# A change to a kernel

A Trainium2 kernel in raw Bass. Each change is traced through the code before it is run; then its result is given, and at the end why.

## The inputs

From the reference program:

~~~python
D_MODEL = 1024
BATCH = 1
SEQ = 256
DEPTH = 1
HEAD_DIM = 64
A_HEADS = 8
DIL_PATTERNS = ((128, 1), (512, 4), (2048, 16))
DIL_BLOCK = 128
B_HEADS = 8
B_KV_HEADS = 2
B_GROUP = B_HEADS // B_KV_HEADS
CMP_LEN = 32
CMP_STRIDE = 16
CMP_HIDDEN = 128
SEL_BLOCK = 64
SEL_TOPN = 16
SEL_Q_CHUNK = 64
CMP_OVERLAP = (1.0, 2.0, 2.0, 2.0, 1.0)
WIN_LEN = 512
WIN_BLOCK = 128
N_BRANCH = 3
REL_BUCKETS = 32
REL_MAX_DIST = 2048
N_HEADS_TOTAL = A_HEADS + B_HEADS
FFN_HIDDEN = ((-(-8 * D_MODEL // 3)) + 255) // 256 * 256
RMS_EPS = 1e-6
A_WIDTH = A_HEADS * HEAD_DIM
B_WIDTH = B_HEADS * HEAD_DIM
KV_WIDTH = B_KV_HEADS * HEAD_DIM
GATE_WIDTH = B_HEADS * N_BRANCH
IN_SPLITS = (A_WIDTH, A_WIDTH, A_WIDTH, B_WIDTH, KV_WIDTH, KV_WIDTH, KV_WIDTH, KV_WIDTH, KV_WIDTH, KV_WIDTH, GATE_WIDTH)
IN_WIDTH = sum(IN_SPLITS)
SCALE = HEAD_DIM ** -0.5
DEPTH_2 = 2
GRID_W = 64
CTX_LEN = 256
ATT_HEADS = 8
ATT_HEAD_DIM = 64
ATT_QK_DIM = ATT_HEADS * 2 * ATT_HEAD_DIM
Q_BLOCK = 128
def setup_inputs(seed=0):
    out = dict(first_inputs(seed))
    for name, value in second_inputs(seed + 1).items():
        if name != "x":
            out[name + "_2"] = value
    return out
def setup_inputs(seed=0):
    import zlib
    import numpy as np
    out = dict(_drawn_inputs(seed))
    spreads = {}
    factors = {'norm1_g': 6.628,
     'rel_bias': 3.438,
     'cmp_k_b1': 8.0,
     'cmp_v_b1': 8.0,
     'norm2_g': 3.781,
     'norm_f_g': 2.703,
     'norm_mix_g_2': 3.022,
     'conv_b_2': 8.0,
     'ssd_d_2': 8.0,
     'ssd_norm_g_2': 5.019,
     'lambda_q1_2': 3.237,
     'lambda_k1_2': 8.0,
     'lambda_q2_2': 6.235,
     'lambda_k2_2': 7.09,
     'attn_subln_g_2': 6.591}
    for name, (base, spread) in spreads.items():
        noise = np.random.default_rng([zlib.crc32(name.encode()), seed]).standard_normal(out[name].shape)
        drawn = base * np.exp(spread * noise) if base else spread * noise
        out[name] = jnp.asarray(drawn.astype(out[name].dtype))
    for name, factor in factors.items():
        out[name] = (out[name] * factor).astype(out[name].dtype)
    return out
~~~

## The kernel

This version passes the check below. Parts that the changes do not touch are left out, as marked.

~~~python
import math
from contextlib import ExitStack
import numpy as np
import concourse.bass as bass
from concourse import mybir
S = 256
T = 512
D = 1024
P = 128
KC = D // P
HD = 64
NEG = -1.0e30
EPS = 1e-6
# ... lines 14 to 16 left out
NG = 8
DI = 2048
# ... lines 19 to 26 left out
SLOTS = 10
# ... lines 28 to 34 stand in the diff
    "c": (0, 96), "cctx": (0, 104), "subln0": (0, 112), "subln1": (0, 113), "kb1": (0, 114), "vb1": (0, 115),
# ... lines 36 to 38 left out
PARAM_SIZE = [116, 96, 96, 96, 96, 96]
# ... lines 40 to 46 stand in the diff
GAP = {"wout1": (0, 0), "down1": (0, 6), "wout20": (0, 10), "f20": (1, 6), "wout21": (1, 10)}
# ... lines 48 to 61 left out
LAST_OF = {"A0k": "A0q", "A1k": "A1q", "A2k": "A2q", "A3k": "A3q", "B01b": "B01a", "B23b": "B23a", "Bkb": "Bka", "Bvb": "Bva"}
# ... lines 63 to 73 left out
def constants():
    c = np.zeros((P, C_END), np.float32)
    p = np.arange(P)
    c[:, C_ID:C_ID + P] = np.eye(P)
# ... lines 78 to 96 stand in the diff
    times = (dist <= 128).astype(int) + (dist % 4 == 0) + (dist % 16 == 0)
    dilated = np.where((dist >= 0) & (times > 0), np.log(np.maximum(times, 1)), NEG)
# ... lines 99 to 101 left out
def span(at, n):
    return slice(at, at + n)
# ... lines 104 to 110 left out
    def col(key, w, at, n=P, k0=0, k1=KC):
# ... lines 112 to 117 left out
            tiles.append((("ada", l, u, j), [(None, w[:, 2 * j:2 * j + 2, 512 * u:512 * u + 512])]))
    def pair(where, at):
        if at in where:
            l, u = where[at]
            ada(l, u)
            ada(l, u + 1)
# ... lines 124 to 126 left out
        elif x in ("c0", "c1"):
            two(x, w1, 2048 + 64 * int(x[1]), 2176 + 64 * int(x[1]))
        elif x in ("B01a", "B01b", "B23a", "B23b"):
            r = {"B01a": 0, "B01b": 1, "B23a": 2, "B23b": 3}[x]
            two(x, w1, 1536 + 64 * r, 1792 + 64 * r)
        elif x in ("Bka", "Bkb", "Bva", "Bvb"):
# ... lines 133 to 139 left out
            tiles.append((("wout1", i, t), [((0, 4, 0, P), wo[:, 0:4, at:at + P])] +
                          [((4, 4, 0, P, 64 * g), half[g][:, :, at:at + P]) for g in range(2)]))
# ... lines 142 to 190 left out
def build(nc, a, out):
# ... lines 192 to 205 left out
    with ctx:
        def sb(name, shape):
            return ctx.enter_context(nc.sbuf_tensor(name, shape, fp32))
# ... lines 209 to 211 left out
        xnT = sb("xnT", [P, KC, T])
        W = sb("W", [P, SLOTS, KC, P])
        BIG = sb("BIG", [P, 16384])
        TMP = sb("TMP", [P, 13000])
        cst = sb("cst", [P, C_END])
# ... lines 217 to 223 stand in the diff
        diag = sb("diag", [P, 4, P])
        r1b = sb("r1b", [P, S])
        PSA = ctx.enter_context(nc.psum_tensor("ps", [P, 8, 512], fp32))
        PS = [PSA[:, b, :] for b in range(8)]
# ... lines 228 to 230 left out
        ones = cst[:, C_ONE:C_ONE + P]
        def carve(region, *shapes):
            at, views = 0, []
            for shape in shapes:
                n = int(np.prod(shape))
                v = region[:, at:at + n]
                if len(shape) > 1:
                    names = "abcd"[:len(shape)]
                    v = v.rearrange(f"p ({' '.join(names)}) -> p {' '.join(names)}",
                                    **{x: k for x, k in zip(names[1:], shape[1:])})
                views.append(v)
                at += n
            assert at <= region.shape[1], (at, region.shape)
            return views
# ... lines 245 to 256 left out
        csb, ec, zs = carve(BIG[:, 8192:], (4, 2, 4, P), (4, 4, P), (2, 2, T))
        hid2, = carve(BIG, (FFC, T))
# ... lines 259 to 266 stand in the diff
        ogt, = carve(TMP[:, 1536:], (2, D))
# ... lines 268 to 275 left out
        x_sq, x_ms, x_rt, x_sc, x_t = (sem(f"x_{n}") for n in ("squares", "mean", "root", "scaled", "transposed"))
# ... lines 277 to 281 left out
        n_sq, n_acc, n_col, n_rt, n_ms, n_dg, n_bc, n_x, n_sh = (
            sem(f"norm_{x}") for x in ("squares", "summed", "columns", "root", "second_mean", "diagonal", "spread",
# ... lines 284 to 286 left out
        u_sc, u_mx, u_ex, u_pn, u_tp, u_pt, u_pv, u_out = (
            {k: sem(f"{k}_{x}") for k in ("att",)}
            for x in ("scores", "max", "exp", "prob", "probT", "probTs", "value", "kept_out"))
        kept = {k: sem(f"{k}_kept") for k in ("att",)}
# ... lines 291 to 299 stand in the diff
                 "below", "mexp", "mready", "eexp", "ec", "ychunk", "y1", "ysq", "acc")
        ssd = {(l, x): sem(f"ssd{l}_{x}") for l in range(2) for x in names}
        csb_in = [sem(f"cs_broadcast{ch}") for ch in range(4)]
        out_t, out_d = sem("out_transposed"), sem("out_stored")
        g_before, at = {}, 0
        for ph, n in GEMMS.items():
# ... lines 306 to 325 left out
        def begin(eng, ph):
            eng.wait_ge(phase_done, BARRIERS[ph])
        def end(eng):
            eng.drain()
            eng.sem_inc(phase_done, 1)
# ... lines 331 to 334 left out
        def made(eng, key):
            n = number[key]
            eng.wait_ge(slot_used[n % SLOTS], n // SLOTS + 1)
        def flat(v):
            return v.rearrange("p a b -> p (a b)")
# ... lines 340 to 371 left out
        def _(pool):
# ... lines 373 to 429 left out
            for l in range(2):
# ... lines 431 to 433 left out
                order = YORDER[l]
# ... lines 435 to 440 stand in the diff
                        R("mexp", 2 * (n_ch * (g - 1) + i) + 2)
# ... lines 442 to 448 left out
                for g in range(NG):
                    for i, ch in enumerate(order):
                        for k, (place, d, _) in enumerate(parts):
                            if place == i:
# ... lines 453 to 455 left out
                                nc.gpsimd.tensor_tensor(e, e, xs[:, 3, ch * P:(ch + 1) * P].unsqueeze(1)
# ... lines 457 to 462 stand in the diff
                            continue
                        R("ysq", 2 * g + t + 1)
                        if 2 * g + t > 1:
# ... lines 466 to 483 stand in the diff
            eps = small[:, 58:59]
            root = small[:, 32:36]
            def rooted(ph, n, l=None, which=0):
# ... lines 487 to 498 left out
                if ph == "down1":
                    A(root[:, 0:2], stat[:, 0:2], ACT.Sqrt, scale=1.0 / D, bias=eps).then_inc(n_rt, 1)
                    act.wait_ge(n_ms, 1)
                    A(root[:, 0:2], root[:, 2:4], ACT.Sqrt, bias=eps).then_inc(n_rt, 1)
# ... lines 503 to 510 stand in the diff
                        for m, lo, hi in segments(T if ph == "down1" else n):
                            last = A(xnT[:, c, lo:hi], xnT[:, c, lo:hi], ACT.Identity,
# ... lines 513 to 519 stand in the diff
            act.dma_start(cst[:, P:C_END], a["const"][:, P:C_END]).then_inc(in_c, 16)
# ... lines 521 to 523 left out
            for t in range(2):
                act.wait_ge(x_ms, t + 1)
                A(small[:, 50 + t:51 + t], small[:, 50 + t:51 + t], ACT.Sqrt).then_inc(x_rt, 1)
            act.wait_ge(g1_t, 1)
            copy(prmT[:, 0, 0:8], PS[6][:, 0:8]).then_inc(g1_e, 1)
            act.wait_ge(g1_e, 1)
            act.wait_ge(x_t, 2)
            for c in range(4, 8):
                A(xnT[:, c, 0:S], PS[c // 2][:, (c % 2) * S:(c % 2) * S + S], ACT.Copy,
                  scale=prmT[:, 0, c:c + 1]).then_inc(x_e[1], 1)
            def keep(x):
                act.wait_ge(p_done, ends.index(x) + 1)
                b = PS[on_bank(x)]
                if x[0] == "A" and x[2] == "k":
                    i = int(x[1])
                    if i >= 2:
                        act.wait_ge(s_sc, max(s for s, u in enumerate(STEPS) if u[0] == f"A{i - 2}") + 1)
                    last = copy(flat(qkA[:, i % 2, :, :]), b)
                elif x[0] == "A":
                    i = int(x[1])
                    if i >= 2:
                        act.wait_ge(s_pv, values_until(max(s for s, u in enumerate(STEPS) if u[0] == f"A{i - 2}")))
                    last = copy(flat(vA[:, i % 2, :, :]), b[:, 0:S])
                elif x in ("B01b", "B23b"):
                    last = copy(flat(qB[:, span(2 * (x == "B23b"), 2), :]), b)
                elif x == "Bkb":
                    last = copy(flat(kB), b)
                elif x == "Bvb":
                    last = copy(vB.rearrange("p b t c -> p (b t c)"), b)
                elif x == "Bg":
                    last = A(flat(gate1), b[:, 0:48], ACT.Sigmoid)
                elif x == "mlp":
                    kb, vb = (prmT[:, 0, span(PARAM_ROWS[n][1], 1)] for n in ("kb1", "vb1"))
                    A(flat(hidk), b[:, 0:30], ACT.Gelu_apprx_tanh, bias=kb)
                    act.wait_ge(set_z, 1)
                    last = A(hidv[:, :, :, 0:15], PS[5][:, 0:30].rearrange("p (g n) -> p g n", g=2).unsqueeze(2)
                             .to_broadcast([P, 2, 4, 15]), ACT.Gelu_apprx_tanh, bias=vb)
                elif x == "cmp":
                    copy(kcmp[:, :], b[:, 0:15])
                    last = copy(flat(vcmp), b[:, 32:32 + P])
                elif x[0] == "h":
                    last = copy(hT[:, int(x[1]), :], b)
                elif x == "par0":
                    last = copy(prmT[:, 0, 8:PARAM_SIZE[0]], b[:, 8:PARAM_SIZE[0]])
                elif x == "pos":
                    last = copy(posT[:, :], b[:, 0:32])
                else:
                    g = int(x[3])
                    last = copy(prmT[:, g, 0:PARAM_SIZE[g]], b[:, 0:PARAM_SIZE[g]])
                last.then_inc(p_kept, 1)
# ... lines 574 to 591 left out
            for s in range(len(STEPS) + 1):
# ... lines 593 to 605 left out
                if s >= 1:
                    turned(s - 1)
# ... lines 608 to 614 stand in the diff
            A(small[:, 12:16], small[:, 8:12], ACT.Exp).then_inc(set_s, 1)
            end(act)
# ... lines 617 to 627 left out
            for l in range(2):
# ... lines 629 to 655 left out
                def decays(g, i):
# ... lines 657 to 670 left out
                    for k, (place, d, _) in enumerate(parts):
                        if place == i:
# ... lines 673 to 675 left out
                            A(ec[:, n % 4, :, :], csb[:, ch, d, :, :], ACT.Exp).then_inc(ssd[l, "eexp"], 1)
                def finish(g):
                    for t in range(2):
                        R("y1", 2 * g + t + 1)
                        if g:
                            R("acc", 2 * g - 1)
# ... lines 682 to 687 stand in the diff
                center(0, 1)
                act.wait_ge(dt_pe, 6 * l + 2)
                copy(flat(tabs[:, 0, :, :]), PS[5][:, 0:256]).then_inc(dt_act, 1)
                act.wait_ge(dt_pe, 6 * l + 3)
                copy(flat(tot), PS[6][:, 0:256]).then_inc(dt_act, 1)
                center(0, 2)
                act.wait_ge(dt_pe, 6 * l + 6)
                A(flat(tabs[:, 3, :, :]), PS[3][:, 0:256], ACT.Exp).then_inc(dt_act, 1)
# ... lines 696 to 703 left out
                for g in range(NG):
                    more = g < NG - 1
# ... lines 706 to 708 left out
                    copy(btm[:, :], PS[6][:, :]).then_inc(ssd[l, "btm"], 1)
# ... lines 710 to 712 left out
                    for t in range(2):
                        A(yz[:, 2 * g + t, 0:n_tok], xs[:, t, 0:n_tok], ACT.Copy,
                          scale=dcol[:, l, span(2 * g + t, 1)]).then_inc(ssd[l, "skip"], 1)
# ... lines 716 to 724 stand in the diff
                        for t in range(4):
                            activated(g + 1, t)
# ... lines 727 to 749 stand in the diff
                    if s >= 2:
                        act.wait_ge(u_pv["att"], 32 * l + s - 1)
                    copy(PTa[:, s % 2, 0:nk], PS[6][:, 0:nk]).then_inc(u_pt["att"], 1)
                def squares_of(s):
                    h, qt = us[s][0:2]
                    act.wait_ge(u_out["att"], 32 * l + s + 1)
# ... lines 756 to 763 stand in the diff
                    if s >= 2:
                        act.wait_ge(u_tp["att"], 32 * l + s - 1)
                    for c in range(2):
                        A(Pa[:, s % 2, c, 0:nk], PS[b + c][:, 0:nk], ACT.Exp, bias=cola[:, s % 4, c:c + 1],
                          accum_out=cola[:, s % 4, 2 + c:3 + c]).then_inc(u_ex["att"], 1)
# ... lines 769 to 781 left out
                squares_of(len(us) - 2)
# ... lines 783 to 788 stand in the diff
                        if i >= 2:
                            act.wait_ge(m_free, 8 * l + i - 1)
                        A(mg[:, i % 2, n, 0:n_tok], PS[4 + 2 * (i % 2) + n][:, 0:n_tok], ACT.Sigmoid).then_inc(m_sig, 1)
# ... lines 792 to 805 left out
        def _(pe):
            mm = nc.tensor.matmul
            def tile(key):
                n = number[key]
                pe.wait_ge(slot_full[n % SLOTS], full_at[n])
                return W[:, n % SLOTS, :, :]
            def give(last, key):
                last.then_inc(slot_used[number[key] % SLOTS], 1)
# ... lines 814 to 824 left out
            def token_major(key, dst, tiles, width):
                w = tile(key)
                for t in range(tiles):
                    for c in range(KC):
                        last = mm(dst(t), xnT[:, c, t * P:(t + 1) * P], w[:, c, 0:width],
                                  start=c == 0, stop=c == KC - 1)
# ... lines 831 to 838 stand in the diff
                    w = wide_slot(number["ada", l, u, j] % SLOTS)
# ... lines 840 to 859 stand in the diff
                one = cst[:, C_ONE:C_ONE + 1]
# ... lines 861 to 1035 left out
            def dense(ph, times, keys_of, dst, rhs, chunks=KC, ready=None, following=None, gapped=None):
                b = g_before[ph]
                n = len(keys_of(0))
                for i in range(times):
                    for t, keys in enumerate(keys_of(i)):
# ... lines 1041 to 1053 stand in the diff
            dense("wout1", 2, single("wout1"), lambda t: PS[4 + t][:, 0:S], lambda k: mix1[:, k, :])
            gap("wout1", 4, S)
            dense("ffn1", FC1 // 2, single("ffn1"), lambda t: PS[4 + t][:, 0:S], x1, ready=scaled("wout1"),
                  gapped="wout1")
# ... lines 1058 to 1060 left out
            for l in range(2):
                nt = wide(l)
# ... lines 1063 to 1108 left out
                def outputs(g, i):
# ... lines 1110 to 1118 left out
                    for pair in range(2):
# ... lines 1120 to 1125 left out
                        for n, term in enumerate(terms):
                            for half, (lhs, rhs) in enumerate(term):
# ... lines 1128 to 1139 stand in the diff
                    last = nc.tensor.transpose(PS[5][:, 64 * ch:64 * ch + 64], xb[0:64, ch * P:(ch + 1) * P], ident[0:64, 0:64])
# ... lines 1141 to 1157 left out
                mm(PS[3][:, 0:256], ones, flat(tot), start=True, stop=True).then_inc(dt_pe, 1)
# ... lines 1159 to 1162 left out
                for g in range(NG):
                    more = g < NG - 1
# ... lines 1165 to 1232 stand in the diff
                        last = mm(PS[2 * (s % 2) + c][:, 0:nk], qk[64 * c:64 * c + 64, h % 2, 0, qt * P:(qt + 1) * P],
                                  qk[64 * c:64 * c + 64, h % 2, 1, k0:k0 + nk], start=True, stop=True)
                    last.then_inc(u_sc["att"], 1)
                def turn(s):
                    nk = us[s][3]
# ... lines 1238 to 1243 stand in the diff
                def values(s):
                    h, qt, k0, nk = us[s]
                    pe.wait_ge(u_pt["att"], 32 * l + s + 1)
                    if qt == 0:
                        pe.wait_ge(kept["att"], 24 * l + 3 * h + 3)
                    if s:
# ... lines 1250 to 1259 stand in the diff
                        ahead = pieces(h + 1) if h < 7 else iter(())
                    scores(s)
                    for _ in range(many):
                        next(ahead, None)
                    if s:
# ... lines 1265 to 1270 stand in the diff
                        next(ahead, None)
                turn(len(us) - 1)
                values(len(us) - 1)
                def gates(i):
                    for n, t in enumerate(("ga", "gs")):
                        if i >= 2:
# ... lines 1277 to 1283 stand in the diff
                        product([("merge", l, i, t)], PS[4 + 2 * (i % 2) + n][:, 0:nt], xn)
                def normed(qt):
                    pe.wait_ge(o_nm, 4 * l + qt + 1)
                    for half in range(2):
                        if qt >= 2:
                            pe.wait_ge(o_kept, 8 * l + 2 * (qt - 2) + half + 1)
# ... lines 1290 to 1311 left out
                def from_merge(k):
                    pe.wait_ge(m_free, 8 * l + k + 1)
                for t in range(4):
# ... lines 1315 to 1326 stand in the diff
                def transposed(c):
# ... lines 1328 to 1340 left out
        def _(dve):
            V = nc.vector
            def prm(name, n=1, k=0):
# ... lines 1344 to 1353 stand in the diff
                dve.drain()
# ... lines 1355 to 1363 left out
            root, inverse = small[:, 32:36], small[:, 36:40]
# ... lines 1365 to 1585 left out
            for l in range(2):
# ... lines 1587 to 1652 left out
                def masked(g, i):
# ... lines 1654 to 1660 left out
                    dve.drain()
# ... lines 1662 to 1667 stand in the diff
                V.tensor_copy(r(csr), PS[7][0:64, :]).then_inc(dt_dve, 4)
# ... lines 1669 to 1678 left out
                for g in range(NG):
                    more = g < NG - 1
# ... lines 1681 to 1713 left out
                    if l == 0:
# ... lines 1715 to 1720 stand in the diff
                        R("ychunk", n_ch * (g + 1))
# ... lines 1722 to 1724 left out
                    for t in range(2):
# ... lines 1726 to 1754 stand in the diff
                    V.tensor_reduce(c[:, 0:2], PSA[:, 2 * (s % 2):2 * (s % 2) + 2, 0:nk], AX.X, ALU.max, negate=True)\
# ... lines 1756 to 1762 left out
                                           op0=ALU.mult, op1=ALU.mult)
# ... lines 1764 to 1769 stand in the diff
                        out_of(s - 1)
                out_of(len(us) - 1)
                dve.wait_ge(o_sq, 32 * l + len(us))
                V.tensor_scalar(oss[:, 0:nq, :], oss[:, 0:nq, :], 1.0 / P, EPS, ALU.mult, ALU.add).then_inc(o_ms, 1)
                dve.wait_ge(o_rt, l + 1)
                V.reciprocal(oss[:, 0:nq, :], oss[:, 0:nq, :])
                dve.drain()
                for qt in range(nq):
                    V.tensor_tensor(otm[:, qt, :, :], otm[:, qt, :, :], oss[:, qt, :].unsqueeze(2).to_broadcast([P, 8, P]),
                                    ALU.mult).then_inc(o_nm, 1)
                for qt in range(nq):
                    for half in range(2):
                        dve.wait_ge(o_tr, 8 * l + 2 * qt + half + 1)
# ... lines 1783 to 1788 stand in the diff
                    made(dve, ("merge", l, i, "so1"))
                    V.tensor_tensor(mg[:, i % 2, 0, 0:nt], mg[:, i % 2, 0, 0:nt], PS[2 * (i % 2)][:, 0:nt], ALU.mult)
                    dve.drain()
                    V.tensor_tensor(mg[:, i % 2, 1, 0:nt], mg[:, i % 2, 1, 0:nt], PS[2 * (i % 2) + 1][:, 0:nt], ALU.mult)\
                        .then_inc(m_done, 1)
                    dve.drain()
                    V.tensor_tensor(mT[:, i, 0:nt], mg[:, i % 2, 0, 0:nt], mg[:, i % 2, 1, 0:nt],
                                    ALU.add).then_inc(m_free, 1)
# ... lines 1797 to 1837 left out
~~~

## The check

Each version is built for the chip and then run in the instruction-level simulator with its race detector on. The run must end, and the outputs must be finite and agree with the reference within bounds. A version can fail by a data race, a semaphore race, a deadlock, NaN or inf, wrong values, a read of memory that it has not written, or a refusal by the build. The simulator fills memory that was never written with NaN and refuses most reads of bytes that still belong to an earlier tile. The race detector takes semaphore waits and drains, with what follows from them, as order. Queue order serves between TensorE's matmuls and transposes, except in the row-tile case below; on another engine it does not order a compute instruction's write after an earlier compute instruction's read, whatever the distance. It also counts as data races, when nothing orders them, two engines on one PSUM bank and 32-partition quadrant, reads included; two matmuls from different row tiles of one tiling mode into one bank and quadrant; and two Pool instructions in which different Q7 cores both read or both write the same 16 partitions, the cores being counted from each operand's start partition. A wait on an engine's compute instruction covers its earlier compute instructions. Most reads of SBUF or PSUM bytes last written under another tensor's name are refused, padding included.

## Change 1, to the kernel above

~~~diff
--- before.py
+++ after.py
@@ -28,7 +28,7 @@
 LINE = 383
 C_ID, C_UP, C_LO, C_ONE, C_PERM = 0, 128, 256, 384, 512
 C_COS, C_SIN, C_CMP, C_SEL = 640, 896, 1152, 1182
-C_END = 1184
+C_END = 1186
 PARAM_ROWS = {
     "norm1_g": (0, 0), "norm2_g": (0, 8), "norm_f_g": (0, 16), "mix0": (0, 24), "mix1": (0, 32),
     "mlp0": (0, 40), "mlp1": (0, 48), "final": (0, 56), "ssdg0": (0, 64), "ssdg1": (0, 80),
@@ -40,7 +40,7 @@
 GEMMS = {"wout1": 8, "ffn1": 2 * FC1, "down1": 8}
 for _l in range(2):
     GEMMS |= {f"wout2{_l}": 8, f"f1{_l}": 32, f"f2{_l}": 8}
-BARRIERS = {"wout1": 3, "att0": 6, "att1": 9}
+BARRIERS = {"wout1": 3}
 NORMS = {"wout1": 0, "down1": 1, "wout20": 2, "f20": 3, "wout21": 4, "f21": 5}
 MID = {("ffn1", 5): (0, 2), ("down1", 1): (0, 4), ("wout20", 0): (0, 8), ("f10", 2): (1, 0), ("f10", 5): (1, 2),
        ("f20", 1): (1, 4), ("wout21", 0): (1, 8)}
@@ -78,19 +78,15 @@
     c[:, C_UP:C_UP + P] = p[:, None] <= p[None]
     c[:, C_LO:C_LO + P] = p[:, None] >= p[None]
     c[:, C_ONE:C_ONE + P] = 1.0
-    for o in range(0, P, 64):
-        for r in range(32):
-            c[o + 32 + r, C_PERM + o + r] = -1.0
-            c[o + r, C_PERM + o + 32 + r] = 1.0
     inv = np.float32(10000.0) ** (-np.arange(16, dtype=np.float32) / 16)
     t = np.arange(S)
     ang = np.concatenate([(t // 64).astype(np.float32)[:, None] * inv, (t % 64).astype(np.float32)[:, None] * inv], 1)
     c[:, C_COS:C_COS + S] = np.cos(ang).T[p % 32]
-    c[:, C_SIN:C_SIN + S] = np.sin(ang).T[p % 32]
+    c[:, C_SIN:C_SIN + S] = np.sin(ang).T[p % 32] * np.where(p % 64 < 32, 1.0, -1.0)[:, None]
     for qt in range(2):
         ends = np.arange(15) * 16 + 31
         c[:, C_CMP + 15 * qt:C_CMP + 15 * qt + 15] = np.where(ends[None] <= (p + 128 * qt)[:, None], 0.0, NEG)
-    for m in range(2):
+    for m in range(4):
         c[m::32, C_SEL + m] = 1.0
     dist = np.arange(LINE) - 127
     hot = (t5_buckets(np.maximum(dist, 0))[None] == np.arange(32)[:, None]).astype(np.float32)
@@ -217,7 +213,7 @@
         prmT = sb("prmT", [P, 6, P])
         modc = sb("modc", [P, 2, 48, 2])
         acol = sb("acol", [P, 2, KC, 2])
-        cact = sb("cact", [P, KC, 32])
+        cact = sb("cact", [P, KC, 34])
         small = sb("small", [P, 64])
         dcol = sb("dcol", [P, 2, 16])
         dall = sb("dall", [P, 2, 32])
@@ -259,8 +255,10 @@
         (tabs, ssq, xs, xc, _, xcd, cbm, btm, mt, H, ysq) = carve(
             TMP, (4, 4, 64), (T,), (4, T), (4, S), (D,), (2, 2, S), (2, 4, P), (T,), (4, 4, P), (2, 3, S), (2, T))
         dtw = carve(BIG[:, 4096:], (T,), (T,), (T,), (T,), (T,), (T,), (4, HD), (T,))
-        (qk, qkt, va, Pa, PTa, cola, otm, oss, junk) = carve(
-            TMP[:, 1536:], (2, 2, T), (2, S), (2, 4, P), (2, 2, T), (2, T), (4, 8), (4, 8, P), (4, 8), (P,))
+        qk, = carve(TMP[:, 1536:], (2, 2, T))
+        va1, cola, oss, junk = carve(TMP[:, 3584:4608], (4, P), (4, 8), (4, 8), (P,))
+        va0, qkt, Pa, PTa, otm = carve(TMP[:, 4608:], (4, P), (2, S), (2, 2, T), (2, T), (4, 8, P))
+        va = [va0, va1]
         mg, = carve(TMP[:, 1536:], (2, 2, T))
         fr, = carve(TMP[:, 1536:], (4, T))
         arow, = carve(TMP[:, 11000:], (2, T))
@@ -291,9 +289,9 @@
         ada_kept, ada_cols, ada_added = sem("ada_rows_kept"), sem("ada_columns"), sem("ada_added")
         ssd_sum, ssd_ms, ssd_rt = sem("ssd_norm_sum"), sem("ssd_norm_mean"), sem("ssd_norm_root")
         g_mid, g_free = sem("gemm_activated"), sem("gemm_free")
-        rot, rot_read, roped, o_sq, o_ms, o_rt, o_nm, o_tr, o_kept, m_sig, m_free, m_done = (
+        rot, roped, o_sq, o_ms, o_rt, o_nm, o_tr, o_kept, m_sig, m_free, m_done = (
             sem(f"att_{x}")
-            for x in ("rotated", "rotation_read", "roped", "squares", "mean", "root", "normed", "transposed", "ready",
+            for x in ("rotated", "roped", "squares", "mean", "root", "normed", "transposed", "ready",
                       "gates", "gates_free", "merged"))
         dt_pe, dt_act, dt_dve, cs_out = sem("dt_pe"), sem("dt_act"), sem("dt_dve"), sem("cs_out")
         names = ("center", "conv", "xs", "gated", "tr", "btm", "xc", "xcd", "cbm", "states", "h", "skip",
@@ -435,6 +433,15 @@
                 n_ch = len(order)
                 parts = state_parts(l)
                 R = lambda x, n: pool.wait_ge(ssd[l, x], n)
+                def rotated(h):
+                    pool.wait_ge(kept["att"], 24 * l + 3 * h + 2)
+                    if h:
+                        pool.wait_ge(roped, 8 * l + h)
+                    for src, dst in ((32, 0), (0, 32), (96, 64), (64, 96)):
+                        last = nc.gpsimd.tensor_tensor(
+                            qkt[dst:dst + 32, :, :], qk[src:src + 32, h % 2, :, 0:S],
+                            cst[src:src + 32, C_SIN:C_SIN + S].unsqueeze(1).to_broadcast([32, 2, S]), ALU.mult)
+                    last.then_inc(rot, 1)
                 def broadcast(g, i):
                     ch = order[i]
                     if g:
@@ -457,6 +464,10 @@
                                                         .to_broadcast([P, 4, P]), ALU.mult).then_inc(ssd[l, "ec"], 1)
                         if g < NG - 1:
                             broadcast(g + 1, i)
+                    if g == NG - 1:
+                        pool.drain()
+                        rotated(0)
+                        pool.drain()
                     nt = wide(l)
                     for t in range(2):
                         if g == 0 and t == 0:
@@ -466,18 +477,19 @@
                             R("acc", 2 * g + t - 1)
                         nc.gpsimd.tensor_tensor(ssq[:, 0:nt], (ysq[:, 0, 0:nt] if g == 0 else ssq[:, 0:nt]),
                                                 ysq[:, t, 0:nt], ALU.add).then_inc(ssd[l, "acc"], 1)
+                for h in range(1, 8):
+                    rotated(h)
         @block.scalar
         def _(act):
             A = nc.scalar.activation
             def copy(dst, src):
                 return A(dst, src, ACT.Copy)
-            def row_copies(l, u, which=(0, 1)):
-                for k in which:
-                    n = 12 * l + u + k
-                    made(act, ("ada", l, u + k, 3))
-                    if n >= 2:
-                        act.wait_ge(ada_cols, n - 1)
-                    copy(arow[:, n % 2, :], PS[n % 2][:, :]).then_inc(ada_kept, 1)
+            def row_copies(l, u):
+                n = 6 * l + u // 2
+                made(act, ("ada", l, u + 1, 3))
+                if n >= 2:
+                    act.wait_ge(ada_cols, n - 1)
+                copy(arow[:, n % 2, :], PS[n % 2][:, :]).then_inc(ada_kept, 1)
             def between(ph, i):
                 if (ph, i) in MID:
                     row_copies(*MID[ph, i])
@@ -503,8 +515,6 @@
                 else:
                     m = 4 if ph in ("wout1", "wout20", "f20") else 2
                     A(root[:, 0:m], stat[:, 0:m], ACT.Sqrt, scale=1.0 / D, bias=eps).then_inc(n_rt, 1)
-                if ph in GAP:
-                    row_copies(*GAP[ph], which=(0,))
                 if l is not None:
                     for c in range(KC):
                         act.wait_ge(n_x, 8 * NORMS[ph] + c + 1)
@@ -513,7 +523,7 @@
                                      bias=modc[:, l, 24 * which + c, m:m + 1])
                         last.then_inc(n_sh, 1)
                 if ph in GAP:
-                    row_copies(*GAP[ph], which=(1,))
+                    row_copies(*GAP[ph])
             act.dma_start(cst[:, C_ID:C_ID + P], a["const"][:, C_ID:C_ID + P]).then_inc(in_id, 16)
             g, r = PARAM_ROWS["norm1_g"]
             act.dma_start(rows[r:r + 8, g, :], a["norm1_g"][0].rearrange("(r p) -> r p", p=P)).then_inc(in_n1, 16)
@@ -608,7 +618,7 @@
                 fill(s, 1)
             act.drain()
             act.wait_ge(set_z, 3)
-            A(cact[:, :, 0:2], prmT[:, 0, 96:112].rearrange("p (m c) -> p c m", m=2), ACT.Silu)
+            A(cact[:, :, 2:4], prmT[:, 0, 96:112].rearrange("p (m c) -> p c m", m=2), ACT.Silu)
             act.wait_ge(in_small, 16 * 13)
             A(small[0:64, 2:4], small[0:64, 2:4], ACT.Exp)
             act.wait_ge(set_s, 1)
@@ -682,6 +692,17 @@
                         y = yz[:, 2 * g + t, 0:n_tok]
                         A(ysq[:, t, 0:n_tok], y, ACT.Square).then_inc(ssd[l, "ysq"], 1)
                         A(y, y, ACT.Copy, scale=prmT[:, 0, span(64 + 16 * l + 2 * g + t, 1)])
+                def keep(h, t):
+                    made(act, ("att", l, h, t))
+                    if t == "q":
+                        A(qk[:, h % 2, 0, 0:n_tok], PS[4 if h else 0][:, 0:n_tok], ACT.Copy, scale=HD ** -0.5).then_inc(kept["att"], 1)
+                    elif t == "k":
+                        copy(qk[:, h % 2, 1, :], PS[5 if h else 1][:, :]).then_inc(kept["att"], 1)
+                    else:
+                        if h >= 2:
+                            act.wait_ge(u_pv["att"], 32 * l + (h - 1) * nq)
+                        copy(flat(va[h % 2]), PS[4 if h else 0][:, :]).then_inc(kept["att"], 1)
+                nq = n_tok // P
                 act.wait_ge(dt_dve, 9 * l + 1)
                 A(e[0:64, :], ax[0:64, :], ACT.Exp, scale=-1.0).then_inc(dt_act, 1)
                 center(0, 0)
@@ -716,9 +737,15 @@
                     if more:
                         center(g + 1, 0)
                         center(g + 1, 1)
+                    else:
+                        R("skip", 2 * NG)
+                        keep(0, "q")
                     if l == 0:
                         decays(g, 2)
                         decays(g, 3)
+                    if not more:
+                        keep(0, "k")
+                        keep(0, "v")
                     if more:
                         center(g + 1, 2)
                         center(g + 1, 3)
@@ -727,23 +754,8 @@
                         for t in range(2):
                             gated(g + 1, t)
                     finish(g)
-                end(act)
                 name = f"att{l}"
-                nq = n_tok // P
                 us = units[name]
-                begin(act, name)
-                act.wait_ge(ssd_ms, l + 1)
-                A(ssq[:, 0:n_tok], ssq[:, 0:n_tok], ACT.Sqrt).then_inc(ssd_rt, 1)
-                def keep(h, t):
-                    made(act, ("att", l, h, t))
-                    if t == "q":
-                        A(qk[:, h % 2, 0, 0:n_tok], PS[4][:, 0:n_tok], ACT.Copy, scale=HD ** -0.5).then_inc(kept["att"], 1)
-                    elif t == "k":
-                        copy(qk[:, h % 2, 1, :], PS[5][:, :]).then_inc(kept["att"], 1)
-                    else:
-                        if h >= 2:
-                            act.wait_ge(u_pv["att"], 32 * l + (h - 1) * nq)
-                        copy(flat(va[:, h % 2, :, :]), PS[4][:, :]).then_inc(kept["att"], 1)
                 def prob_t(s):
                     nk = us[s][3]
                     act.wait_ge(u_tp["att"], 32 * l + s + 1)
@@ -756,8 +768,6 @@
                     if s:
                         act.wait_ge(o_sq, 32 * l + s)
                     A(junk[:, :], otm[:, qt, h, :], ACT.Square, accum_out=oss[:, qt, h:h + 1]).then_inc(o_sq, 1)
-                for t in "qkv":
-                    keep(0, t)
                 for s, (h, qt, k0, nk) in enumerate(us):
                     b = 2 * (s % 2)
                     act.wait_ge(u_mx["att"], 32 * l + s + 1)
@@ -783,6 +793,8 @@
                 squares_of(len(us) - 1)
                 act.wait_ge(o_ms, l + 1)
                 A(oss[:, 0:nq, :], oss[:, 0:nq, :], ACT.Sqrt).then_inc(o_rt, 1)
+                act.wait_ge(ssd_ms, l + 1)
+                A(ssq[:, 0:n_tok], ssq[:, 0:n_tok], ACT.Sqrt).then_inc(ssd_rt, 1)
                 for i in range(8):
                     for n, t in enumerate(("ga", "gs")):
                         made(act, ("merge", l, i, t))
@@ -831,8 +843,8 @@
                 give(last, key)
                 return last
             def ada_rows(l, u):
-                n = 12 * l + u
-                if n >= 2:
+                n, second = 6 * l + u // 2, u % 2
+                if n >= 2 and not second:
                     pe.wait_ge(ada_kept, n - 1)
                 for j in range(4):
                     tile(("ada", l, u, j))
@@ -840,20 +852,18 @@
                     for k in range(2):
                         c = 2 * j + k
                         g = 32 * (c % 4)
-                        last = mm(PS[n % 2][g:g + 32, :], cact[:, c, :], w[:, k, :], start=c < 4, stop=c >= 4)
+                        last = mm(PS[n % 2][g:g + 32, :], cact[:, c, span(2 - 2 * second, 32)], w[:, k, :],
+                                  start=not second and c < 4, stop=bool(second) and c >= 4)
                     give(last, ("ada", l, u, j))
             def ada_columns(l, u):
-                n = 12 * l + u
+                n = 6 * l + u // 2
                 pe.wait_ge(ada_kept, n + 1)
-                if n >= 2:
-                    pe.wait_ge(ada_added, n // 2)
+                if n:
+                    pe.wait_ge(ada_added, n)
                 for t in range(4):
-                    last = mm(PS[2][:, 8 * (n % 2) + 2 * t:8 * (n % 2) + 2 * t + 2], arow[:, n % 2, t * P:(t + 1) * P],
-                              cst[:, C_SEL:C_SEL + 2], start=True, stop=True)
+                    last = mm(PS[2][:, 4 * t:4 * t + 4], arow[:, n % 2, t * P:(t + 1) * P],
+                              cst[:, C_SEL:C_SEL + 4], start=True, stop=True)
                 last.then_inc(ada_cols, 1)
-            def pair(step, at):
-                for k in range(2):
-                    step(at[0], at[1] + k)
             def statistic(ph, m):
                 k = NORMS[ph]
                 stat = PS[6 if ph == "f21" else 3]
@@ -1041,13 +1051,14 @@
                         pe.wait_ge(g_free, b + t + 5 - 4 if i == 0 else i * n + (b + t + 5 - n))
                         product(keys, dst(t), rhs, chunks=chunks, ready=ready if i + t == 0 else None)
                         if t == 0 and (ph, i - 1) in MID:
-                            pair(ada_columns, MID[ph, i - 1])
+                            ada_columns(*MID[ph, i - 1])
                         if i == 0 and t == 1 and gapped is not None:
-                            pair(ada_columns, GAP[gapped])
+                            ada_columns(*GAP[gapped])
                         if following is not None:
                             following(i * n + t)
                     if (ph, i) in MID:
-                        pair(ada_rows, MID[ph, i])
+                        for k in range(2):
+                            ada_rows(MID[ph, i][0], MID[ph, i][1] + k)
             def single(ph):
                 return lambda i: [[(ph, i, t)] for t in range(4)]
             begin(pe, "wout1")
@@ -1128,12 +1139,46 @@
                                 last = mm(PS[2 + pair][64 * half:64 * half + 64, ch * P:(ch + 1) * P], lhs, rhs,
                                           start=n == 0, stop=n == len(terms) - 1)
                     last.then_inc(ssd[l, "ychunk"], 1)
+                def pieces(h):
+                    bq, bk = (4, 5) if h else (0, 1)
+                    w = tile(("att", l, h, "q"))
+                    if h == 0:
+                        R("gated", 2 * NG)
+                    if h == 1:
+                        R("xcd", 3 * NG)
+                        R("xc", NG)
+                    if h:
+                        pe.wait_ge(kept["att"], 24 * l + 3 * h)
+                    for c in range(KC):
+                        last = mm(PS[bq][:, 0:nt], w[:, c, :], xnT[:, c, 0:nt], start=c == 0, stop=c == KC - 1)
+                        if c in (1, 3, 5):
+                            yield
+                    give(last, ("att", l, h, "q"))
+                    yield
+                    w = tile(("att", l, h, "k"))
+                    if h:
+                        pe.wait_ge(kept["att"], 24 * l + 3 * h - 1)
+                    for c in range(KC):
+                        last = mm(PS[bk][:, :], w[:, c, :], xnT[:, c, :], start=c == 0, stop=c == KC - 1)
+                        if c in (1, 3, 5):
+                            yield
+                    give(last, ("att", l, h, "k"))
+                    yield
+                    w = tile(("att", l, h, "v"))
+                    pe.wait_ge(kept["att"], 24 * l + 3 * h + 1)
+                    for t in range(4):
+                        for c in range(KC):
+                            last = mm(PS[bq][:, t * P:(t + 1) * P], xnT[:, c, t * P:(t + 1) * P], w[:, c, :],
+                                      start=c == 0, stop=c == KC - 1)
+                        if t == 3:
+                            give(last, ("att", l, h, "v"))
+                        yield
                 xb, ax, e, den, z, w2, tot, csr = dtw
                 product([("dt", l)], PS[4][0:64, :], xa, 64, ready=shifted("f20" if l else "down1"))
                 pe.drain()
                 pe.sem_inc(dt_pe, 1)
                 front(0, 0)
-                pair(ada_columns, GAP["f20" if l else "down1"])
+                ada_columns(*GAP["f20" if l else "down1"])
                 front(0, 1)
                 pe.wait_ge(dt_dve, 9 * l + 3)
                 for ch in range(4):
@@ -1165,68 +1210,46 @@
                     turned(g)
                     if more:
                         front(g + 1, 0)
+                    else:
+                        head0 = pieces(0)
+                        for _ in range(4):
+                            next(head0)
                     states(g, 0)
                     states(g, 1)
                     if more:
                         front(g + 1, 1)
+                    else:
+                        for _ in range(2):
+                            next(head0)
                     if l == 0:
                         outputs(g, 0)
                         outputs(g, 1)
                     states(g, 2)
                     if more:
                         front(g + 1, 2)
-                    if more:
                         front(g + 1, 3)
+                    else:
+                        for _ in range(4):
+                            next(head0)
                     outputs(g, 0 if l else 2)
                     outputs(g, 1 if l else 3)
                     if more:
                         front(g + 1, 4)
                         front(g + 1, 5)
-                end(pe)
+                    else:
+                        for _ in head0:
+                            pass
                 ph = f"att{l}"
                 nq = nt // P
                 us = units[ph]
-                begin(pe, ph)
-                pe.wait_ge(ssd[l, "acc"], 2 * NG - 1)
-                mm(PS[0][:, 0:nt], ones, ssq[:, 0:nt], start=True, stop=True).then_inc(ssd_sum, 1)
-                def pieces(h):
-                    w = tile(("att", l, h, "q"))
-                    if h:
-                        pe.wait_ge(kept["att"], 24 * l + 3 * h)
-                    for c in range(KC):
-                        last = mm(PS[4][:, 0:nt], w[:, c, :], xnT[:, c, 0:nt], start=c == 0, stop=c == KC - 1)
-                        if c in (1, 3, 5):
-                            yield
-                    give(last, ("att", l, h, "q"))
-                    yield
-                    w = tile(("att", l, h, "k"))
-                    if h:
-                        pe.wait_ge(rot_read, 8 * l + h)
-                    for c in range(KC):
-                        last = mm(PS[5][:, :], w[:, c, :], xnT[:, c, :], start=c == 0, stop=c == KC - 1)
-                        if c in (1, 3, 5):
-                            yield
-                    give(last, ("att", l, h, "k"))
-                    yield
-                    w = tile(("att", l, h, "v"))
-                    pe.wait_ge(kept["att"], 24 * l + 3 * h + 1)
-                    for t in range(4):
-                        for c in range(KC):
-                            last = mm(PS[4][:, t * P:(t + 1) * P], xnT[:, c, t * P:(t + 1) * P], w[:, c, :],
-                                      start=c == 0, stop=c == KC - 1)
-                        if t == 1:
-                            pe.wait_ge(kept["att"], 24 * l + 3 * h + 2)
-                            for n in range(2):
-                                turned = mm(PS[5][:, n * S:(n + 1) * S], cst[:, C_PERM:C_PERM + P], qk[:, h % 2, n, 0:S],
-                                            start=True, stop=True)
-                            turned.then_inc(rot, 1)
-                        if t == 3:
-                            give(last, ("att", l, h, "v"))
-                        yield
                 def scores(s):
                     h, qt, k0, nk = us[s]
                     if qt == 0:
                         pe.wait_ge(roped, 8 * l + h + 1)
+                    if s == 0:
+                        pe.wait_ge(kept["att"], 24 * l + 3)
+                    elif s == 1:
+                        R("y1", 2 * NG)
                     if s >= 2:
                         pe.wait_ge(u_ex["att"], 64 * l + 2 * (s - 1))
                     for c in range(2):
@@ -1238,6 +1261,8 @@
                     pe.wait_ge(u_pn["att"], 32 * l + s + 1)
                     if s:
                         pe.wait_ge(u_pt["att"], 32 * l + s)
+                    else:
+                        pe.wait_ge(ssd_ms, l + 1)
                     for kb in range(nk // P):
                         last = nc.tensor.transpose(PS[6][:, kb * P:(kb + 1) * P], Pa[:, s % 2, 0, kb * P:(kb + 1) * P], ident)
                     last.then_inc(u_tp["att"], 1)
@@ -1250,10 +1275,8 @@
                         pe.wait_ge(u_out["att"], 32 * l + s)
                     for kb in range(nk // P):
                         last = mm(PS[7][:, qt * P:(qt + 1) * P], PTa[:, s % 2, kb * P:(kb + 1) * P],
-                                  va[:, h % 2, k0 // P + kb, :], start=kb == 0, stop=kb == nk // P - 1)
+                                  va[h % 2][:, k0 // P + kb, :], start=kb == 0, stop=kb == nk // P - 1)
                     last.then_inc(u_pv["att"], 1)
-                for _ in pieces(0):
-                    pass
                 many = 12 // (3 * nq)
                 for s, (h, qt, k0, nk) in enumerate(us):
                     if qt == 0:
@@ -1265,6 +1288,9 @@
                         turn(s - 1)
                     for _ in range(many):
                         next(ahead, None)
+                    if s == 0:
+                        R("acc", 2 * NG - 1)
+                        mm(PS[6][:, 0:nt], ones, ssq[:, 0:nt], start=True, stop=True).then_inc(ssd_sum, 1)
                     if s:
                         values(s - 1)
                     for _ in range(many):
@@ -1277,7 +1303,6 @@
                             pe.wait_ge(m_sig, 16 * l + 2 * (i - 2) + n + 1)
                         else:
                             pe.wait_ge(kept["att"], 24 * l + 24)
-                            pe.wait_ge(rot_read, 8 * l + 8)
                             if i == 1:
                                 pe.wait_ge(u_pt["att"], 32 * l + len(us))
                                 pe.wait_ge(u_out["att"], 32 * l + len(us))
@@ -1315,12 +1340,13 @@
                     pe.wait_ge(m_sig, 16 * l + 13 + t)
                     product([(f"wout2{l}", 0, t)], PS[4 + t][:, 0:nt], lambda k: mT[:, k, 0:nt],
                             ready=None if t else from_merge)
-                pair(ada_rows, MID[f"wout2{l}", 0])
+                for k in range(2):
+                    ada_rows(l, MID[f"wout2{l}", 0][1] + k)
                 for t in range(4):
                     pe.wait_ge(g_free, freed(f"wout2{l}", t))
                     product([(f"wout2{l}", 1, t)], PS[4 + t][:, 0:nt], lambda k: mT[:, k, 0:nt])
                     if t == 0:
-                        pair(ada_columns, MID[f"wout2{l}", 0])
+                        ada_columns(*MID[f"wout2{l}", 0])
                 gap(f"wout2{l}", nt // P, nt)
                 dense(f"f1{l}", 8, single(f"f1{l}"), lambda t: PS[4 + t][:, 0:nt], xn, ready=shifted(f"wout2{l}"),
                       gapped=f"wout2{l}")
@@ -1344,10 +1370,11 @@
                 g, r = PARAM_ROWS[name]
                 return prmT[:, g, r + k:r + k + n]
             def adds(l, u):
-                dve.wait_ge(ada_cols, 12 * l + u + 2)
-                V.tensor_tensor(modc[:, l, 4 * u:4 * u + 8, :], PS[2][:, 0:16].rearrange("p (t m) -> p t m", m=2),
-                                prmT[:, 1, 48 * l + 4 * u:48 * l + 4 * u + 8].unsqueeze(2).to_broadcast([P, 8, 2]),
-                                ALU.add).then_inc(ada_added, 1)
+                dve.wait_ge(ada_cols, 6 * l + u // 2 + 1)
+                V.tensor_tensor(modc[:, l, 4 * u:4 * u + 8, :].rearrange("p (u t) m -> p u t m", u=2),
+                                PS[2][:, 0:16].rearrange("p (t u m) -> p u t m", u=2, m=2),
+                                prmT[:, 1, 48 * l + 4 * u:48 * l + 4 * u + 8].rearrange("p (u t) -> p u t", u=2)
+                                .unsqueeze(3).to_broadcast([P, 2, 4, 2]), ALU.add).then_inc(ada_added, 1)
                 if u not in (2, 8):
                     return
                 which, name = (0, f"mix{l}") if u == 2 else (1, f"mlp{l}")
@@ -1662,6 +1689,12 @@
                     V.tensor_tensor(mt[:, (c - 1) % 4, :, :], mt[:, (c - 1) % 4, :, :], mt[:, c % 4, :, :], ALU.add)\
                         .then_inc(ssd[l, "mready"], 1)
                 adds(*GAP["f20" if l else "down1"])
+                def rope(h):
+                    cs = lambda c: cst[:, c:c + S].unsqueeze(1).to_broadcast([P, 2, S])
+                    dve.wait_ge(rot, 8 * l + h + 1)
+                    V.tensor_tensor(qk[:, h % 2, :, 0:S], qk[:, h % 2, :, 0:S], cs(C_COS), ALU.mult)
+                    dve.drain()
+                    V.tensor_tensor(qk[:, h % 2, :, 0:S], qk[:, h % 2, :, 0:S], qkt[:, :, :], ALU.add).then_inc(roped, 1)
                 conv(0, 0)
                 conv(0, 1)
                 dve.wait_ge(dt_pe, 6 * l + 4)
@@ -1715,6 +1748,8 @@
                         masked(g, 3)
                     if more:
                         conv(g + 1, 3)
+                    if not more:
+                        rope(0)
                     R("skip", 2 * g + 2)
                     R("gated", 2 * g + 2)
                     for t in range(2):
@@ -1726,29 +1761,14 @@
                         y = yz[:, 2 * g + t, 0:nt]
                         V.tensor_tensor(y, y, zs[:, g % 2, t, 0:nt], ALU.mult).then_inc(ssd[l, "y1"], 1)
                 dve.wait_ge(cs_out, 16 * (l + 1))
-                end(dve)
                 name = f"att{l}"
                 nq = nt // P
                 us = units[name]
-                begin(dve, name)
-                dve.wait_ge(ssd_sum, l + 1)
-                V.tensor_scalar(ssq[:, 0:nt], PS[0][:, 0:nt], 1.0 / DI, EPS, ALU.mult, ALU.add).then_inc(ssd_ms, 1)
-                dve.wait_ge(ssd_rt, l + 1)
-                V.reciprocal(ssq[:, 0:nt], ssq[:, 0:nt])
-                def rope(h):
-                    cs = lambda c: cst[:, c:c + S].unsqueeze(1).to_broadcast([P, 2, S])
-                    dve.wait_ge(rot, 8 * l + h + 1)
-                    V.tensor_tensor(qkt[:, :, :], PS[5][:, :].rearrange("p (n t) -> p n t", n=2), cs(C_SIN), ALU.mult)\
-                        .then_inc(rot_read, 1)
-                    V.tensor_tensor(qk[:, h % 2, :, 0:S], qk[:, h % 2, :, 0:S], cs(C_COS), ALU.mult)
-                    dve.drain()
-                    V.tensor_tensor(qk[:, h % 2, :, 0:S], qk[:, h % 2, :, 0:S], qkt[:, :, :], ALU.add).then_inc(roped, 1)
                 def out_of(s):
                     h, qt = us[s][0:2]
                     dve.wait_ge(u_pv["att"], 32 * l + s + 1)
                     V.tensor_scalar(otm[:, qt, h, :], PS[7][:, qt * P:(qt + 1) * P], cola[:, s % 4, 4:5], None, ALU.mult)\
                         .then_inc(u_out["att"], 1)
-                rope(0)
                 for s, (h, qt, k0, nk) in enumerate(us):
                     c = cola[:, s % 4, :]
                     dve.wait_ge(u_sc["att"], 32 * l + s + 1)
@@ -1764,6 +1784,9 @@
                     dve.drain()
                     V.scalar_tensor_tensor(out=Pa[:, s % 2, 0, 0:nk], in0=Pa[:, s % 2, 1, 0:nk], scalar=c[:, 6:7],
                                            in1=Pa[:, s % 2, 0, 0:nk], op0=ALU.mult, op1=ALU.add).then_inc(u_pn["att"], 1)
+                    if s == 0:
+                        dve.wait_ge(ssd_sum, l + 1)
+                        V.tensor_scalar(ssq[:, 0:nt], PS[6][:, 0:nt], 1.0 / DI, EPS, ALU.mult, ALU.add).then_inc(ssd_ms, 1)
                     if h < 7 and qt == nq - 1 and l == 1:
                         rope(h + 1)
                     if s:
@@ -1783,6 +1806,9 @@
                         V.tensor_scalar(attT[:, 4 * half:4 * half + 4, qt * P:(qt + 1) * P],
                                         PS[2 * (qt % 2) + half][:, :].rearrange("p (h q) -> p h q", h=4),
                                         small[:, 24 + l:25 + l], None, ALU.mult).then_inc(o_kept, 1)
+                dve.wait_ge(ssd_rt, l + 1)
+                V.reciprocal(ssq[:, 0:nt], ssq[:, 0:nt])
+                dve.drain()
                 for i in range(8):
                     dve.wait_ge(m_sig, 16 * l + 2 * i + 2)
                     V.tensor_tensor(mg[:, i % 2, 1, 0:nt], mg[:, i % 2, 1, 0:nt], ssq[:, 0:nt], ALU.mult)
~~~

### Trace

1. Hunks in order.
 - C_END 1184→1186; BARRIERS loses att0/att1.
 - Constants: the permutation is dropped, a sign goes into C_SIN, C_SEL gets four columns.
 - cact is 34 wide.
 - Attention views of TMP are laid out anew; va becomes a list.
 - rot_read is removed.
 - Pool gains `rotated(h)`, with drains around head 0.
 - Act: one row copy per ada pair, cact written at 2:4, head 0's keeps moved into the last SSD group, the ssq root moved later.
 - PE: two ada row sets share bank n%2, columns 4 wide; `pieces(0)` runs on banks 0/1 inside g=7; ssd_sum goes to PS[6].
 - DVE: `adds` regrouped, rope reads qkt, rope(0) in g=7, ssd_ms at s=0, reciprocal later.

2. Ada arithmetic. For second=0, `span(2, 32)` reads columns 2:34, so the data is output rows g+0,1. For second=1, columns 0:32 put it at rows g+2,3. `start=not second and c < 4` opens each quadrant g=0,32,64,96 once, and c=4..7 and the second set add. In the second set nothing starts, so in rows g+2,3 the first set's zero columns contribute 0 and bits are set. The selectors `c[m::32, C_SEL + m]`, m<4, give PS[2] columns 4t+2u+m, and `"p (t u m) -> p u t m"` maps them to modc chunk 4u+t. 1182+4=1186. Zero columns of cact come from a left-out memset; the `set_z` wait before the overlapping data write fits a whole-tile memset.

3. Ada counts. Pairs run n=0..11 in GAP/MID order. Rows n≥2 wait ada_kept n-1 (copy n-2, same bank). Columns wait ada_kept n+1 and ada_added n; adds waits ada_cols n+1. Does front(0,0) overwrite uncopied rows? For down1 n=3 and for f20 n=9, both odd, bank 1; ada_columns stands before front(0,1) and waits the copy. Front's and gap's banks are left out, though the later `gated` wait fits fronts on 0/1.

4. Rotation sign. Old: out[o+r] = -x[o+32+r], out[o+32+r] = x[o+r], times sin at p%32. New: dst 0 takes src 32, where C_SIN is negated; dst 32 takes src 0, positive. The same holds for 64/96. Equal. Both inputs start at the same partition, all in SBUF and 32 wide.

5. Pool cores. In `rotated`, cores 0,1 serve partitions from each operand's start, so 32-47 belongs to core 0, but to core 2 in a full-width instruction. The Trainium skill's GPSIMD reference says consecutive Pool instructions are no barrier. Head 0 has drains on both sides. Does head 1 race with the last `acc` add? No drain stands there. rotated(1) waits kept 24l+5, which needs PE's k tile of head 1. That is call 8 of pieces(1). For l=0, many=1, three calls per step: it falls in s=2. For l=1, many=2: calls 1-4 come before the s=0 acc wait, call 8 in s=1. PE has passed `R("acc", 2 * NG - 1)` =15, and the count is 1+7·2=15. So acc→PE→act→Pool orders it. Four instructions within one head keep the same cores per partition group. rotated(7) of layer 0 precedes layer 1's Pool work through rot, roped and the products that follow.

6. TMP layout in floats. SSD: ssq 1024, xs 1536, xc 3584, unused 4608, xcd 5632, cbm 6656, btm 7680, mt 8192, H 10240, ysq 11776..12800. Attention: qk 1536..3584, va1 3584, cola 4096, oss 4128, junk 4160..4288, va0 4608, qkt 5120, Pa 5632, PTa 7680, otm 8704..12800 within 13000. Early writes (va0, qkt) land in the unused piece; q and k of head 0 land in xs[0], xs[1].

7. Who still reads xs[0:2] when keep(0,q) writes? Act's skip products are closed by `R("skip", 2 * NG)`. PE's reads in turned(7) precede the q product whose `give` act awaits through `made`, and a wait covers earlier PE instructions. k is the same.

8. The other overlays without the barrier. cola is written by DVE after u_sc, behind all SSD matmuls and their xcd waits. Pa, by act after u_mx: DVE and PE are covered. PTa after u_tp. otm qt3 lies on ysq, which Pool reads; out_of(3) follows u_pv, issued after PE's acc wait. H and mt are behind PE as well. va1 is written after `made` of head 1's v. qk[:,1] on xs[2:4] follows made of head 1 and the ec→outputs chain for Pool's read.

9. Banks. pieces(0): q on bank 0 after gated 2NG; v on bank 0 after kept 24l+1; k on bank 1. Scores 0 wait kept 24l+3, freeing 0 and 1; scores 1 wait y1 16, freeing 2 and 3. Head 1 on 4/5 comes after roped, xcd and xc. h≥2's k waits 24l+3h-1, the copy of k(h-1). PS[6] for ssd_sum follows acc 15, which follows ysq, y1 and hence act's and DVE's earlier reads; turn(0) waits ssd_ms. The gates' dropped rot_read wait is sound because bank 5's only reader is now act, covered by kept 24l+24.

10. Can g=7 cycle? `pieces(0)` yields 12 times: 4 (q), 2, 4 (k done, v t=0,1), rest. Act: keep q, decays 2/3 (l=0), keep k, keep v, finish. PE's v waits keep q, which needs only q and skip. The end of PE's k follows outputs 0,1 for l=0, needing decays 0,1, which belong before keep q. Pool's rotated(0) waits kept 2 after its ec work and after acc reached 13, which finish(7) wants. DVE's rope(0) waits rot after all masks; y1 follows; nothing PE needs for k comes after rope(0) on DVE. Closed, with the unprinted state lines read as placed before line 1715.

11. Attention loop. PE s=0: scores, two helpings of pieces, acc, ssd_sum; acc needs y1, which DVE gives before its s=0. DVE s=0 ends by waiting ssd_sum; turn(0) on PE comes at s=1. No loop. rope(h) multiplies after rot, and rotated(h) waits roped 8l+h before rewriting qkt. For h=0 of layer 1 the whole first layer lies between.

12. ssq at the end: act's root after o_rt waits ssd_ms and precedes the gates; DVE waits ssd_rt, takes the reciprocal, drains, then multiplies. The transposes and o_kept need none of it. phase_done now reaches only 3, and wout1 is the only barrier left in the dictionary.

13. Weighing. No fault is found in the printed lines. The riskiest access is head 1's 32-partition Pool work after the full-width acc add without a drain, closed by `R("acc", 2 * NG - 1)` ahead of PE's k product. What remains are unprinted pieces: the cact memset, front's and gap's banks, the state order on DVE. The forecast is a pass.

Verdict before the run: it passes the check (chance of passing: 83 in 100).

### Result

The version passed the check. It also gave the right result on a Trainium2 chip.

## Why change 1 passed

A near version failed with a data race:

~~~text
RaceCondition: Serialization hazard (Pool instruction with Q7 core 2 reading SBUF partitions 32-47 then Pool instruction with Q7 core 0 reading SBUF partitions 32-47): the earlier instruction is Pool instruction #181 and engine Pool is only synchronized with Pool instructions through #177 when the current instruction issues; two Q7 cores both reading, or both writing, the same 16 SBUF partitions at the same time can corrupt data and hang the Pool engine (seen on trn2 hardware). Make the Pool engine wait for the earlier instruction's completion before it issues the current one.
Earlier instruction:
[cut]
~~~

From that version to this one:

~~~diff
--- before.py
+++ after.py
@@ -466,5 +466,7 @@
                             broadcast(g + 1, i)
                     if g == NG - 1:
+                        pool.drain()
                         rotated(0)
+                        pool.drain()
                     nt = wide(l)
                     for t in range(2):
@@ -1807,4 +1809,5 @@
                 dve.wait_ge(ssd_rt, l + 1)
                 V.reciprocal(ssq[:, 0:nt], ssq[:, 0:nt])
+                dve.drain()
                 for i in range(8):
                     dve.wait_ge(m_sig, 16 * l + 2 * i + 2)
~~~

The easiest place to break is where Pool's full-width work meets `rotated(0)` in the last SSD group. The first rotation instruction reads from `src` 32 for 32 partitions. Since Q7 cores are counted from the operand's start partition, core 0 serves partitions 32-47 there. The full-width `ec` multiplies before it give the same partitions to core 2.

The near version lacks both `pool.drain()` lines around `rotated(0)`, and its message names that pairing: core 2 reading 32-47, then core 0 reading 32-47, with Pool synchronized only through #177 while the earlier instruction is #181. Likely #181 is one of those multiplies; its text is cut. The first drain orders it. The second drain guards the opposite step, from the rotations to the full-width `ssq` add; no printed run isolates it.

The rule comes from the check and the message. The Trainium skill's GPSIMD reference agrees that consecutive Pool instructions are no barrier between cores.

Later heads need no drain at their start. `rotated(1)` waits for head 1's k copy, and PE issues the end of that product only after `R("acc", 2 * NG - 1)`, that is 15, which is all of 1 + 7·2 adds.

The near version also lacks `dve.drain()` after the `ssq` reciprocal, which orders its first reader; the message does not concern it.

The trace in hindsight. The forecast was right. Step 5 decided it: it set core 0 against core 2 on partitions 32-47, exactly the pair in the near version's message, saw the drains on both sides of head 0, and closed head 1 through the acc count of 15. Recounted, call 8 of `pieces(1)` ends the k product, in s=2 for layer 0 and s=1 for layer 1. Step 12 noted the added DVE drain. Steps 2, 3, 7, 8 and 10 leaned on left-out lines: the zeroing of `cact`, the banks of `front` and `gap`, `turned`, the `ec` order and the DVE state order. The pass settles those doubts for the check, and the chip run gave the right result.

To carry over. When 32-partition Pool instructions starting at partition 32, 64 or 96 are placed among full-width ones, map each operand's partitions to cores from its own start and find a drain or a chain of waits at both borders.
